# A change to a kernel

A Trainium2 kernel in Tile for eight cores. Each change is traced through the code before it is run; then its result is given, and at the end why.

## The inputs

From the reference program:

~~~python
D_MODEL = 1024
BATCH = 1
SEQ = 512
DEPTH = 2
CHUNK = 64
EPS = 1e-6
A_HEADS = 4
A_WIDTH = D_MODEL
A_HEAD_DIM = A_WIDTH // A_HEADS
CONV_WIDTH = 4
B_HEADS = 8
B_WIDTH = D_MODEL
B_HEAD_DIM = B_WIDTH // B_HEADS
SB_BLOCK = 128
POOL_WINDOWS = (2, 4, 8, 16)
C_GROUPS = len(POOL_WINDOWS)
C_WIDTH = 2 * D_MODEL
C_GROUP_DIM = C_WIDTH // C_GROUPS
N_EVEN = (DEPTH + 1) // 2
N_ODD = DEPTH // 2
EVEN_SPLITS = [A_WIDTH] * 5 + [A_HEADS] * 2 + [B_WIDTH] * 4
EVEN_IN = sum(EVEN_SPLITS)
EVEN_OUT = A_WIDTH + B_WIDTH
ODD_IN = 2 * C_WIDTH
kernel_name = "hybrid_mlstm_stickbreak_pool_trunk"
_drawn_inputs = setup_float32
def setup_float32(seed: int = 0) -> dict:
    key = jax.random.key(0)
    ks = jax.random.split(key, 14)
    f32 = jnp.float32
    x = jax.random.normal(ks[0], (BATCH, SEQ, D_MODEL), f32)
    pre_norm_g = 1.0 + 0.02 * jax.random.normal(ks[1], (DEPTH, D_MODEL), f32)
    post_norm_g = 1.0 + 0.02 * jax.random.normal(ks[2], (DEPTH, D_MODEL), f32)
    w_in_ab = jax.random.normal(ks[3], (N_EVEN, D_MODEL, EVEN_IN), f32) * D_MODEL ** -0.5
    conv_qk = jax.random.normal(ks[4], (N_EVEN, CONV_WIDTH, 2 * A_WIDTH), f32) * CONV_WIDTH ** -0.5
    bias_i = 0.1 * jax.random.normal(ks[5], (N_EVEN, A_HEADS), f32)
    bias_f = 3.0 + 3.0 * jax.random.uniform(ks[6], (N_EVEN, A_HEADS), f32)
    head_norm_g = 1.0 + 0.02 * jax.random.normal(ks[7], (N_EVEN, A_WIDTH), f32)
    w_out_ab = jax.random.normal(ks[8], (N_EVEN, EVEN_OUT, D_MODEL), f32) * EVEN_OUT ** -0.5
    w_in_c = jax.random.normal(ks[9], (N_ODD, D_MODEL, ODD_IN), f32) * D_MODEL ** -0.5
    pool_w = jax.random.normal(ks[10], (N_ODD, C_GROUPS, C_GROUP_DIM, C_GROUP_DIM), f32) * C_GROUP_DIM ** -0.5
    pool_scale = 1.0 + 0.1 * jax.random.normal(ks[11], (N_ODD, C_WIDTH), f32)
    w_out_c = jax.random.normal(ks[12], (N_ODD, C_WIDTH, D_MODEL), f32) * C_WIDTH ** -0.5
    return {"x": x, "pre_norm_g": pre_norm_g, "post_norm_g": post_norm_g,
            "w_in_ab": w_in_ab, "conv_qk": conv_qk, "bias_i": bias_i, "bias_f": bias_f,
            "head_norm_g": head_norm_g, "w_out_ab": w_out_ab,
            "w_in_c": w_in_c, "pool_w": pool_w, "pool_scale": pool_scale, "w_out_c": w_out_c}
def setup_float32(seed=0):
    import zlib
    import numpy as np
    out = dict(_drawn_inputs(seed))
    spreads = {}
    factors = {'post_norm_g': 2.75, 'bias_i': 8.0, 'head_norm_g': 4.288}
    for name, (base, spread) in spreads.items():
        noise = np.random.default_rng([zlib.crc32(name.encode()), seed]).standard_normal(out[name].shape)
        drawn = base * np.exp(spread * noise) if base else spread * noise
        out[name] = __import__('jax').numpy.asarray(drawn.astype(out[name].dtype))
    for name, factor in factors.items():
        out[name] = (out[name] * factor).astype(out[name].dtype)
    return out
def setup_inputs():
    return {k: jnp.asarray(v).astype(jnp.bfloat16) for k, v in setup_float32(0).items()}
~~~

## The kernel

This version passes the check below.

~~~python
import numpy as np
import ml_dtypes
import concourse.bass as bass
from concourse import mybir
F32 = mybir.dt.float32
BF16 = mybir.dt.bfloat16
AF = mybir.ActivationFunctionType
OP = mybir.AluOpType
ET = mybir.EngineType
GROUPS = [list(range(8))]
EPS = 1e-6
def input_shard_spec():
    return {}
def _tables():
    p = np.arange(128)
    ident = (p[:, None] == p[None, :]).astype(np.float32)
    tri = (p[:, None] <= p[None, :]).astype(np.float32)
    negstrict = -(p[:, None] > p[None, :]).astype(np.float32)
    negones = -np.ones((128, 128), np.float32)
    ones = np.ones((128, 128), np.float32)
    pair = ((p[:, None] % 32) == (p[None, :] % 32)).astype(np.float32)
    cb = np.concatenate([ident, negstrict, negones], 1)
    cf = np.concatenate([ident, tri, ones, pair], 1)
    t = np.arange(512)
    q, tt = p // 32, p % 32
    tok = lambda i, r: (r + q) * 64 + i * 32 + tt
    pool = np.zeros((4, 3, 128, 2, 128), np.float32)
    for g, w in enumerate((2, 4, 8, 16)):
        cnt = np.minimum(t + 1, w)
        d = t[None, :] - t[:, None]
        full = ((d >= 0) & (d < w)) / cnt[None, :] - (d == 0)
        for b in range(2):
            for i in range(2):
                pool[g, b, :, i, :] = full[tok(0, 4 * b)][:, tok(i, 4 * b)]
        pool[g, 2, :, 0, :] = full[tok(1, 0)][:, tok(1, 0)]
        pool[g, 2, :, 1, :] = full[tok(1, 0)][:, tok(0, 1)]
    pool = np.ascontiguousarray(np.transpose(pool, (0, 2, 1, 3, 4)).reshape(4, 128, 768))
    bf = ml_dtypes.bfloat16
    return cb.astype(bf), cf, pool.astype(bf)
def kernel(tc, ins, outs):
    nc = tc.nc
    out = outs[0]
    x = ins["x"]
    cb_np, cf_np, pool_np = _tables()
    cb_d = nc.inline_tensor(cb_np, name="cb_tab")
    cf_d = nc.inline_tensor(cf_np, name="cf_tab")
    pool_d = nc.inline_tensor(pool_np, name="pool_tab")
    pid = nc.partition_id()
    p4 = pid % 4
    with (
        tc.sbuf_pool(name="const", bufs=1) as cp,
        tc.sbuf_pool(name="wts", bufs=1) as wp,
        tc.psum_pool(name="ps", bufs=8) as pp,
        tc.manual_schedule(engines={ET.PE, ET.Activation, ET.DVE, ET.Pool, ET.SP}),
    ):
        def psum(dtype=F32, name="ps"):
            n = 512 if dtype == F32 else 1024
            return pp.tile([128, n], dtype, tag="ps", name=name)
        cb = cp.tile([128, 3 * 128], BF16, name="cb")
        cf = cp.tile([128, 4 * 128], F32, name="cf")
        ident = cb[:, 0:128]
        negstrict = cb[:, 128:256]
        negones = cb[:, 256:384]
        identf = cf[:, 0:128]
        trif = cf[:, 128:256]
        onesf = cf[:, 256:384]
        pairf = cf[:, 384:512]
        poolT = cp.tile([128, 3, 2, 128], BF16, name="poolT")
        rows_g = cp.tile([8, 128], BF16, name="rows_g")
        rows_c = cp.tile([16, 128], BF16, name="rows_c")
        rows_p = cp.tile([2, 128], BF16, name="rows_p")
        colg = cp.tile([128, 8], F32, name="colg")
        colc = cp.tile([128, 16], F32, name="colc")
        epst = cp.tile([128, 1], F32, name="epst")
        xown = cp.tile([128, 2, 256], BF16, name="xown")
        gvec = cp.tile([128, 3, 256], BF16, name="gvec")
        gate_b = cp.tile([128, 2], BF16, name="gate_b")
        hng = cp.tile([128, 256], BF16, name="hng")
        gT = cp.tile([128, 8, 2, 64], BF16, name="gT")
        h1T = cp.tile([128, 2, 8, 32], BF16, name="h1T")
        g2T = [cp.tile([128, 8, 64], BF16, name="g2T%d" % i) for i in range(2)]
        x2 = cp.tile([128, 2, 256], BF16, name="x2")
        rec1 = cp.tile([128, 8, 2, 64], BF16, name="rec1")
        rec2 = [cp.tile([128, 8, 256], BF16, name="rec2%d" % i) for i in range(2)]
        rec3 = [cp.tile([128, 8, 64], BF16, name="rec3%d" % i) for i in range(2)]
        rec4 = [cp.tile([128, 8, 256], BF16, name="rec4%d" % i) for i in range(2)]
        w_out0 = wp.tile([128, 16, 1024], BF16, name="w_out0")
        w_out1 = wp.tile([128, 16, 1024], BF16, name="w_out1")
        wpc = wp.tile([128, 8, 512], BF16, name="wpc")
        wzc = wp.tile([128, 8, 256], BF16, name="wzc")
        poolw = wp.tile([128, 4, 256], BF16, name="poolw")
        w_in_r = ins["w_in_ab"][0, :, :].rearrange("(j p) c -> p j c", p=128)
        arm = tc.tile_pool(name="arm", bufs=1)
        sp = arm.__enter__()
        hT = sp.tile([128, 8, 512], BF16, name="hT")
        xt = wp.tile([128, 4, 1024], BF16, name="xt")
        W = sp.tile([128, 8, 5, 256], BF16, name="W")
        Wv = sp.tile([128, 8, 264], BF16, name="Wv")
        def load_x(b):
            nc.sync.dma_start(out=xt[:, b, :], in_=x[0, b * 128:(b + 1) * 128, :])
        def warm(pool, func):
            t = pool.tile([128, 1], F32, tag="warm", bufs=1, name="warm")
            nc.scalar.activation(t[:], epst[:], func)
        idle = cp.tile([128, 512], BF16, name="idle")
        def keep_clock(n):
            ps = psum()
            for _ in range(n):
                nc.tensor.matmul(ps[:], lhsT=idle[:, 0:128], rhs=idle[:], start=True, stop=True)
        nc.vector.memset(idle[:], 0.0)
        keep_clock(5)
        nc.vector.memset(epst[:], EPS)
        mhalf = cp.tile([128, 1], F32, name="mhalf")
        nc.vector.memset(mhalf[:], -0.5)
        nc.scalar.dma_start(out=rows_g[:], in_=ins["pre_norm_g"][0, :].rearrange("(j p) -> j p", p=128))
        nc.sync.dma_start(out=ident, in_=cb_d[:, 0:128])
        load_x(0)
        load_x(1)
        seg0 = p4 * 256 + (pid // 4) * 5128
        nc.sync.dma_start(out=Wv[:, :, 256:264], in_=w_in_r[:, :, 5120:5128])
        nc.sync.dma_start(out=Wv[:, :, 0:256], in_=w_in_r[:, :, bass.ds(seg0 + 2048, 256)])
        load_x(2)
        load_x(3)
        for seg in (1, 0, 3):
            nc.sync.dma_start(out=W[:, :, seg, :], in_=w_in_r[:, :, bass.ds(seg0 + seg * 1024, 256)])
        nc.gpsimd.dma_start(out=cb[:, 128:384], in_=cb_d[:, 128:384])
        warm(cp, AF.Softplus)
        cctx = tc.collective(
            replica_groups=GROUPS, sems=7,
            shared_outs=[rec1[:], rec2[0][:], rec2[1][:], rec3[0][:], rec3[1][:], rec4[0][:], rec4[1][:]])
        cc = cctx.__enter__()
        def inv_sqrt(dst, src, add):
            nc.gpsimd.tensor_scalar(dst, src, add, None, OP.add)
            nc.gpsimd.tensor_tensor(dst, dst, mhalf[:, 0:1], OP.pow)
        def load_w(dst, src, k0, k1):
            nc.sync.dma_start(out=dst[:, k0:k1, :], in_=src[0, k0 * 128:k1 * 128, :].rearrange("(k p) c -> p k c", p=128))
        def fold_t(j):
            tp = psum(BF16)
            for e in range(2):
                for c in range(4):
                    o = (e * 4 + c) * 128
                    nc.tensor.transpose(tp[:, o:o + 128], wpc[:, j + e, c * 128:(c + 1) * 128], ident)
            dstv = wpT[:, :, j * 128:(j + 2) * 128].rearrange("p c (e d) -> p e c d", e=2)
            srcv = tp[:].rearrange("p (e c d) -> p e c d", e=2, c=4)
            if j % 4:
                nc.vector.tensor_copy(dstv, srcv)
            else:
                nc.scalar.copy(dstv, srcv)
        def load_late():
            nc.gpsimd.dma_start(out=poolT[:], in_=pool_d[bass.ds(pid // 2, 1), :, :].rearrange("o p f -> p (o f)"))
            nc.sync.dma_start(out=wpc[:], in_=ins["w_in_c"][0, :, bass.ds((pid // 2) * 512, 512)].rearrange("(j p) c -> p j c", p=128))
            nc.sync.dma_start(out=poolw[:], in_=ins["pool_w"][0, bass.ds(pid // 2, 1), :, bass.ds((pid % 2) * 256, 256)].rearrange("o (j p) c -> p (o j) c", p=128))
            nc.sync.dma_start(out=rows_p[:], in_=ins["pool_scale"][0, bass.ds(pid * 256, 256)].rearrange("(j p) -> j p", p=128))
            for k in range(0, 16, 4):
                load_w(w_out0, ins["w_out_ab"], k, k + 4)
            for q in range(4):
                sl = slice(32 * q, 32 * q + 32)
                cs = slice(256 * q, 256 * q + 256)
                nc.sync.dma_start(out=xown[sl, :, :], in_=x[0, bass.ds(pid * 64, 64), cs].rearrange("(i t) c -> t i c", i=2))
                nc.sync.dma_start(out=gvec[sl, 0:2, :], in_=ins["post_norm_g"][:, cs].partition_broadcast(32))
                nc.sync.dma_start(out=gvec[sl, 2, :], in_=ins["pre_norm_g"][1, cs].partition_broadcast(32))
            nc.sync.dma_start(out=wzc[:], in_=ins["w_in_c"][0, :, bass.ds(pid * 256 + 2048, 256)].rearrange("(j p) c -> p j c", p=128))
        class Start:
            def __init__(self, sp):
                self.sp = sp
                self.tp = [None] * 4
                self.r = sp.tile([128, 4], F32, name="r")
                self.rb = sp.tile([128, 2, 4, 128], BF16, tag="rb", bufs=1, name="rb")
                self.rh = sp.tile([128, 2, 4], BF16, name="rh2")
                self.rbc = sp.tile([128, 512], F32, name="rbc")
            def cols(self):
                rp = psum(BF16)
                nc.tensor.transpose(rp[:, 0:8], rows_g[:], ident[0:8, 0:8])
                nc.vector.tensor_copy(colg[:], rp[:, 0:8])
            def square(self, b):
                junk = self.sp.tile([128, 1024], BF16, tag="junk", bufs=1, name="junk")
                ss = self.sp.tile([128, 1], F32, tag="ss", bufs=4, name="ss")
                nc.scalar.activation(junk[:], xt[:, b, :], AF.Square, scale=1.0 / 32, accum_out=ss[:])
                return ss
            def recip(self, b, q):
                inv_sqrt(self.r[:, b:b + 1], q[:], EPS)
            def trans(self, b):
                tp = psum(BF16)
                for j in range(8):
                    nc.tensor.transpose(tp[:, j * 128:(j + 1) * 128], xt[:, b, j * 128:(j + 1) * 128], ident)
                self.tp[b] = tp
            def evac(self, b):
                nc.vector.tensor_tensor(
                    hT[:, :, b * 128:(b + 1) * 128], self.tp[b][:].rearrange("p (j t) -> p j t", j=8),
                    colg[:].unsqueeze(2).broadcast_to([128, 8, 128]), OP.mult)
            def row_sb(self):
                nc.vector.tensor_copy(self.rh[:, 0, :], self.r[:])
                nc.vector.tensor_tensor(self.rh[:, 1, :], self.r[:], self.rh[:, 0, :], OP.subtract)
                nc.vector.tensor_copy(self.rb[:, 0, :, :], self.rh[:, 0, :].unsqueeze(2).broadcast_to([128, 4, 128]))
                nc.vector.tensor_copy(self.rb[:, 1, :, :], self.rh[:, 1, :].unsqueeze(2).broadcast_to([128, 4, 128]))
            def row(self):
                ps = psum()
                for b in range(4):
                    for e in range(2):
                        nc.tensor.matmul(ps[:, b * 128:(b + 1) * 128], lhsT=self.rb[:, e, b, :], rhs=ident,
                                         start=(e == 0), stop=(e == 1))
                nc.scalar.copy(self.rbc[:], ps[:])
            def run(self, vproj):
                self.cols()
                keep_clock(2)
                q = [None] * 4
                for b in range(2):
                    self.trans(b)
                    q[b] = self.square(b)
                    self.evac(b)
                    self.recip(b, q[b])
                keep_clock(4)
                q[2] = self.square(2)
                q[3] = self.square(3)
                vproj(0)
                self.trans(2)
                self.evac(2)
                self.recip(2, q[2])
                vproj(1)
                self.trans(3)
                self.evac(3)
                self.recip(3, q[3])
                self.row_sb()
                vproj(2)
                vproj(3)
                self.row()
        def proj_fm(seg, cblk):
            ps = psum()
            for j in range(8):
                nc.tensor.matmul(ps[:], lhsT=W[:, j, seg, cblk * 128:(cblk + 1) * 128], rhs=hT[:, j, :], start=(j == 0), stop=(j == 7))
            return ps
        def branch_a(sp):
            nc.sync.dma_start(out=W[:, :, 4, :], in_=w_in_r[:, :, bass.ds(p4 * 256 + 4096, 256)])
            nc.gpsimd.dma_start(
                out=rows_c[:],
                in_=ins["conv_qk"][0, :, :].rearrange("k (w r) -> (k w) r", w=2)[:, bass.ds(p4 * 256, 256)].rearrange("m (j p) -> m j p", p=128))
            nc.gpsimd.dma_start(out=gate_b[:, 0:1], in_=ins["bias_i"][0, bass.ds(p4, 1)].partition_broadcast(128))
            nc.gpsimd.dma_start(out=gate_b[:, 1:2], in_=ins["bias_f"][0, bass.ds(p4, 1)].partition_broadcast(128))
            nc.gpsimd.dma_start(out=hng[:], in_=ins["head_norm_g"][0, bass.ds(p4 * 256, 256)].partition_broadcast(128))
            nc.gpsimd.dma_start(out=cf[:], in_=cf_d[:, :])
            load_late()
            V = sp.tile([128, 4, 256], BF16, tag="Va", name="V")
            ones1 = sp.tile([128, 1], BF16, name="ones1")
            nc.vector.memset(ones1[:], 1.0)
            zero1 = sp.tile([128, 1], F32, name="zero1")
            nc.vector.memset(zero1[:], 0.0)
            gt = sp.tile([128, 4, 8], F32, tag="gt", name="gt")
            st = Start(sp)
            def vproj(b):
                ps = psum()
                for j in range(8):
                    nc.tensor.matmul(ps[:, 0:264], lhsT=hT[:, j, b * 128:(b + 1) * 128], rhs=Wv[:, j, :], start=(j == 0), stop=(j == 7))
                nc.vector.tensor_scalar(gt[:, b, :], ps[:, 256:264], st.r[:, b:b + 1], None, OP.mult)
                nc.scalar.activation(V[:, b, :], ps[:, 0:256], AF.Copy, scale=st.r[:, b:b + 1])
            st.run(vproj)
            rhalf = sp.tile([128, 4], F32, name="rhalf")
            nc.vector.tensor_scalar(rhalf[:], st.r[:], 0.5, None, OP.mult)
            rp = psum(BF16)
            nc.tensor.transpose(rp[:, 0:16], rows_c[:], ident[0:16, 0:16])
            nc.vector.tensor_copy(colc[:], rp[:, 0:16])
            def sm(name, n=4):
                return sp.tile([128, n], F32, tag=name, name=name)
            ig = sm("ig"); fx = sm("fx"); spf = sm("spf"); spx = sm("spx")
            cC = sm("cC"); aa = sm("aa"); Mp = sm("Mp"); fl = sm("fl"); flr = sm("flr")
            bias32 = sm("bias32", 2)
            nc.vector.tensor_copy(bias32[:], gate_b[:])
            nc.vector.tensor_scalar(fx[:], gt[:, :, bass.ds(p4 + 4, 1)].rearrange("p b o -> p (b o)"), bias32[:, 1:2], None, OP.add)
            nc.vector.tensor_scalar(ig[:], gt[:, :, bass.ds(p4, 1)].rearrange("p b o -> p (b o)"), bias32[:, 0:1], None, OP.add)
            nc.scalar.activation(spf[:], fx[:], AF.Softplus, scale=-1.0)
            nc.vector.memset(spx[:, 0:1], 0.0)
            for b in range(1, 4):
                nc.vector.tensor_tensor(spx[:, b:b + 1], spx[:, b - 1:b], spf[:, b - 1:b], OP.add)
            qk = sp.tile([128, 4, 512], BF16, tag="qk", name="qk")
            acc = {}
            def tap(w, c, k):
                i = k * 4 + w * 2 + c
                return colc[:, i:i + 1]
            def conv_mm(w, c, after=None):
                ps = proj_fm(w, c)
                if after:
                    after()
                u = sp.tile([128, 512], F32, tag="u", bufs=2, name="u")
                nc.vector.tensor_tensor(u[:], ps[:], st.rbc[:], OP.mult)
                a = sp.tile([128, 512], F32, tag="acc", bufs=4, name="acc")
                nc.scalar.activation(a[:], u[:], AF.Copy, scale=tap(w, c, 3))
                t0 = None
                if (w, c) != (0, 1):
                    t0 = sp.tile([128, 512], F32, tag="t0", bufs=2, name="t0")
                    nc.gpsimd.tensor_scalar(t0[:], u[:], tap(w, c, 0), None, OP.mult)
                acc[w, c] = (a, u, t0)
            def conv_taps(w, c):
                a, ps, t0 = acc[w, c]
                for k in ((2, 1) if t0 else (2, 1, 0)):
                    sh = 3 - k
                    nc.vector.scalar_tensor_tensor(a[:, sh:], ps[:, 0:512 - sh], tap(w, c, k), a[:, sh:], OP.mult, OP.add)
                if t0:
                    nc.gpsimd.tensor_tensor(a[:, 3:], a[:, 3:], t0[:, 0:509], OP.add)
            def conv_act(w, c):
                nc.scalar.activation(qk[:, w * 2 + c, :], acc[w, c][0][:], AF.Silu)
            conv_mm(1, 0)
            conv_taps(1, 0)
            pc = psum()
            abw = sp.tile([128, 4, 128], F32, tag="rb", bufs=1, name="abw")
            conv_mm(1, 1, lambda: (
                nc.tensor.matmul(pc[:, 0:4], lhsT=trif, rhs=spf[:], start=True, stop=False),
                nc.tensor.matmul(pc[:, 0:4], lhsT=onesf, rhs=spx[:], start=False, stop=True),
                nc.vector.tensor_copy(cC[:], pc[:, 0:4]),
                nc.vector.tensor_tensor(aa[:], cC[:], ig[:], OP.add),
                nc.vector.tensor_copy(abw[:], aa[:].unsqueeze(2).broadcast_to([128, 4, 128]))))
            conv_taps(1, 1)
            conv_mm(0, 0)
            abc_ps = psum()
            for b in range(4):
                nc.tensor.matmul(abc_ps[:, b * 128:(b + 1) * 128], lhsT=abw[:, b, :], rhs=identf, start=True, stop=True)
            Mbc = sp.tile([128, 512], F32, tag="Mbc", name="Mbc")
            nc.vector.tensor_tensor_scan(Mbc[:], abc_ps[:], zero1[:].broadcast_to([128, 512]), 0.0, OP.max, OP.max)
            Wt = []
            for s in range(4):
                n = 512 - 128 * s
                wt = sp.tile([128, n], F32, tag="Wt%d" % s, name="wt")
                nc.scalar.activation(wt[:], Mbc[:, s * 128:], AF.Exp, bias=aa[:, s:s + 1], scale=-1.0)
                Wt.append(wt)
            conv_taps(0, 0)
            conv_mm(0, 1)
            so = sp.tile([128, 4, 256], BF16, tag="so", name="so")
            zg = sp.tile([128, 4, 256], BF16, tag="zg", name="zg")
            def oz_mm(b):
                ps = psum()
                for j in range(8):
                    nc.tensor.matmul(ps[:], lhsT=hT[:, j, b * 128:(b + 1) * 128], rhs=W[:, j, 3:5, :], start=(j == 0), stop=(j == 7))
                return ps
            def oz_act(b, ps):
                nc.scalar.activation(so[:, b, :], ps[:, 0:256], AF.Tanh, scale=rhalf[:, b:b + 1])
                nc.scalar.activation(zg[:, b, :], ps[:, 256:512], AF.Silu, scale=st.r[:, b:b + 1])
                nc.gpsimd.tensor_tensor(zg[:, b, :], zg[:, b, :], hng[:], OP.mult)
            ozp = [oz_mm(0)]
            for b in range(4):
                jk = sp.tile([128, 128], F32, tag="jk", bufs=1, name="jk")
                nc.vector.scalar_tensor_tensor(jk[:], Mbc[:, b * 128:(b + 1) * 128], 1.0, identf, OP.mult, OP.mult, accum_out=Mp[:, b:b + 1])
            nc.vector.tensor_tensor(flr[:], cC[:], Mp[:], OP.subtract)
            nc.scalar.activation(fl[:], flr[:], AF.Exp)
            conv_taps(0, 1)
            for wt in Wt:
                nc.gpsimd.affine_select(out=wt[:, 0:128], in_=wt[:, 0:128], pattern=[[1, 128]], compare_op=OP.is_ge, fill=0.0, base=0, channel_multiplier=-1)
            conv_act(1, 0)
            conv_act(1, 1)
            conv_act(0, 0)
            conv_act(0, 1)
            oz_act(0, ozp[0])
            ozp.append(oz_mm(1))
            oz_act(1, ozp[1])
            ozp.append(oz_mm(2))
            oz_act(2, ozp[2])
            ozp.append(oz_mm(3))
            oz_act(3, ozp[3])
            P = []
            for s in range(4):
                n = 512 - 128 * s
                ps = psum()
                for c in range(2):
                    nc.tensor.matmul(ps[:, 0:n], lhsT=qk[:, 2 + c, s * 128:(s + 1) * 128], rhs=qk[:, c, s * 128:], start=(c == 0), stop=(c == 1))
                pt = sp.tile([128, n], BF16, tag="P%d" % s, name="pt")
                nc.vector.scalar_tensor_tensor(pt[:], ps[:, 0:n], 0.0625, Wt[s][:], OP.mult, OP.mult)
                P.append(pt)
            keep_clock(2)
            nps = []
            def num(b):
                ps = psum()
                for s in range(b + 1):
                    nc.tensor.matmul(ps[:, 0:256], lhsT=P[s][:, (b - s) * 128:(b - s + 1) * 128], rhs=V[:, s, :], start=(s == 0), stop=(s == b))
                nps.append(ps)
            for b in range(3):
                num(b)
            pd = psum()
            for b in range(4):
                for s in range(b + 1):
                    nc.tensor.matmul(pd[:, b:b + 1], lhsT=P[s][:, (b - s) * 128:(b - s + 1) * 128], rhs=ones1[:], start=(s == 0), stop=(s == b))
            num(3)
            keep_clock(2)
            fold_t(0)
            dm = sm("dm"); dn = sm("dn"); e4 = sm("e4"); ss2 = sm("ss2"); rh = sm("rh")
            hz = []
            for b in range(4):
                ha = sp.tile([128, 256], F32, tag="ha", bufs=4, name="ha")
                nc.vector.scalar_tensor_tensor(ha[:], so[:, b, :], 1.0, nps[b][:, 0:256], OP.add, OP.mult)
                hj = sp.tile([128, 256], F32, tag="hj", bufs=1, name="hj")
                nc.scalar.activation(hj[:], ha[:], AF.Square, scale=1.0 / 16, accum_out=ss2[:, b:b + 1])
                z = sp.tile([128, 256], BF16, tag="hz", bufs=4, name="hz")
                (nc.vector if b >= 2 else nc.gpsimd).tensor_tensor(z[:], ha[:], zg[:, b, :], OP.mult)
                hz.append(z)
                if b == 1:
                    nc.vector.scalar_tensor_tensor(dm[:], pd[:, 0:4], -1.0, fl[:], OP.mult, OP.max)
                    nc.vector.tensor_tensor(dn[:], pd[:, 0:4], dm[:], OP.max)
                    nc.vector.scalar_tensor_tensor(e4[:], dn[:], 4.0 * EPS, dn[:], OP.mult, OP.mult)
            for b in range(4):
                inv_sqrt(rh[:, b:b + 1], ss2[:, b:b + 1], e4[:, b:b + 1])
                ya = sp.tile([128, 256], BF16, tag="ya", bufs=4, name="ya")
                nc.vector.tensor_scalar(ya[:], hz[b][:], rh[:, b:b + 1], None, OP.mult)
                tp = psum(BF16)
                for c in range(2):
                    nc.tensor.transpose(tp[:, c * 128:(c + 1) * 128], ya[:, c * 128:(c + 1) * 128], ident)
                src = tp[:, 0:256].rearrange("p (c s t) -> p c s t", c=2, s=2)
                dst = gT[:, 2 * b:2 * b + 2, :, :].rearrange("p s c t -> p c s t")
                if b == 3:
                    nc.vector.tensor_copy(dst, src)
                else:
                    nc.scalar.copy(dst, src)
        def branch_b(sp):
            nc.gpsimd.dma_start(out=cf[:], in_=cf_d[:, :])
            load_late()
            V = sp.tile([128, 4, 256], BF16, tag="Va", name="Vb")
            qk = sp.tile([128, 4, 512], BF16, tag="qk", name="qkb")
            sz = sp.tile([128, 2, 512], BF16, tag="sz", name="sz")
            S32 = [[None] * 4, [None] * 4]
            ZP = [[None] * 4, [None] * 4]
            SBm = [[None] * 4, [None] * 4]
            AA = [[None] * 4, [None] * 4]
            ZN = []
            st = Start(sp)
            def vproj(b):
                ps = psum()
                for j in range(8):
                    nc.tensor.matmul(ps[:, 0:256], lhsT=hT[:, j, b * 128:(b + 1) * 128], rhs=Wv[:, j, 0:256], start=(j == 0), stop=(j == 7))
                nc.scalar.activation(V[:, b, :], ps[:, 0:256], AF.Copy, scale=st.r[:, b:b + 1])
            def q_proj(h):
                ps = proj_fm(0, h)
                nc.vector.scalar_tensor_tensor(qk[:, h, :], ps[:], 128.0 ** -0.5, st.rbc[:], OP.mult, OP.mult)
            def k_proj(h):
                ps = proj_fm(1, h)
                nc.vector.tensor_tensor(qk[:, 2 + h, :], ps[:], st.rbc[:], OP.mult)
            def scores(h):
                for k in range(4):
                    n = 512 - 128 * k
                    ps = psum()
                    nc.tensor.matmul(ps[:, 0:n], lhsT=qk[:, 2 + h, k * 128:(k + 1) * 128], rhs=qk[:, h, k * 128:], start=True, stop=False, skip_group_check=True)
                    ZP[h][k] = ps
            def softplus(h):
                for k in (3, 2, 1, 0):
                    n = 512 - 128 * k
                    s32 = sp.tile([128, n], F32, tag="s32%d" % k, bufs=2, name="s32")
                    nc.scalar.activation(s32[:], ZP[h][k][:, 0:n], AF.Softplus)
                    S32[h][k] = s32
                    sb = sp.tile([128, n], BF16, tag="sb%d" % k, bufs=2, name="sb")
                    nc.gpsimd.affine_select(out=sb[:], in_=s32[:], pattern=[[1, n]], compare_op=OP.is_gt, fill=0.0, base=0, channel_multiplier=-1)
                    SBm[h][k] = sb
            def cums(h):
                for k in (3, 2, 1, 0):
                    n = 512 - 128 * k
                    ps = ZP[h][k]
                    for k2 in range(3, k, -1):
                        off = (k2 - k) * 128
                        nc.tensor.matmul(ps[:, off:n], lhsT=negones, rhs=SBm[h][k2][:], start=False, stop=False, skip_group_check=True)
                    nc.tensor.matmul(ps[:, 0:n], lhsT=negstrict, rhs=SBm[h][k][:], start=False, stop=True, skip_group_check=True)
            def sub(h):
                for k in (3, 2, 1, 0):
                    n = 512 - 128 * k
                    s32 = S32[h][k]
                    nc.vector.tensor_tensor(s32[:], ZP[h][k][:, 0:n], s32[:], OP.subtract)
            def expo(h):
                for k in (3, 2, 1, 0):
                    n = 512 - 128 * k
                    a = sp.tile([128, n], BF16, tag="A%d" % k, bufs=2, name="a")
                    nc.scalar.activation(a[:], S32[h][k][:], AF.Exp)
                    nc.gpsimd.affine_select(out=a[:, 0:128], in_=a[:, 0:128], pattern=[[1, 128]], compare_op=OP.is_gt, fill=0.0, base=0, channel_multiplier=-1)
                    AA[h][k] = a
            def attend(h):
                po = psum()
                for k in range(4):
                    nc.tensor.matmul(po[:, k * 128:512], lhsT=V[:, k, h * 128:(h + 1) * 128], rhs=AA[h][k][:], start=(k == 0), stop=(k == 3), skip_group_check=True)
                nc.vector.scalar_tensor_tensor(
                    gT[:, :, h, :], po[:].rearrange("p (s t) -> p s t", s=8), 0.5, sz[:, h, :].rearrange("p (s t) -> p s t", s=8), OP.mult, OP.mult)
            def zproj(h):
                ps = proj_fm(3, h)
                zn = sp.tile([128, 512], F32, tag="zn", bufs=2, name="zn")
                nc.vector.tensor_tensor(zn[:], ps[:], st.rbc[:], OP.mult)
                ZN.append(zn)
            def zact(h):
                th = sp.tile([128, 512], F32, tag="th", bufs=2, name="th")
                nc.scalar.activation(th[:], ZN[h][:], AF.Tanh, scale=0.5)
                nc.vector.scalar_tensor_tensor(sz[:, h, :], th[:], 1.0, ZN[h][:], OP.add, OP.mult)
            st.run(vproj)
            q_proj(0)
            k_proj(0)
            q_proj(1)
            scores(0)
            softplus(0)
            k_proj(1)
            cums(0)
            sub(0)
            scores(1)
            softplus(1)
            zproj(0)
            expo(0)
            cums(1)
            sub(1)
            zact(0)
            zproj(1)
            expo(1)
            attend(0)
            zact(1)
            attend(1)
            fold_t(0)
        wpT = xt
        with tc.If(pid >= 4) as cmp:
            with tc.tile_pool(name="arm_b", bufs=1) as sp:
                branch_b(sp)
        with cmp.Else():
            with tc.tile_pool(name="arm_a", bufs=1) as sp:
                branch_a(sp)
        arm.__exit__(None, None, None)
        with tc.tile_pool(name="tail", bufs=1) as sp:
            def alltoall(dst, src, i):
                inc = cc.remote_dma_broadcast_einops(
                    dst[:].rearrange("p r c t -> p r (c t)"), src[:].rearrange("p s c t -> p s (c t)"),
                    remote_sem=cc.sems[i], rearrange="R p S f -> S p R f")
                cc.wait_inc(cc.sems[i], inc, acquire=[dst[:]])
            def allgather(dst, src, i):
                inc = cc.remote_dma_broadcast_einops(dst[:], src, remote_sem=cc.sems[i], repeat="R p f -> S p R f")
                cc.wait_inc(cc.sems[i], inc, acquire=[dst[:]])
            def alltoall2(dst, src, i):
                inc = cc.remote_dma_broadcast_einops(dst[:], src[:], remote_sem=cc.sems[i], rearrange="R p S f -> S p R f")
                cc.wait_inc(cc.sems[i], inc, acquire=[dst[:]])
            def square(src, ss):
                jk = sp.tile([128, 256], BF16, tag="rjk", bufs=2, name="rjk")
                nc.scalar.activation(jk[:], src, AF.Square, scale=1.0 / 32, accum_out=ss)
            def pairs(src):
                ps = psum()
                n = src.shape[1]
                nc.tensor.matmul(ps[:, 0:n], lhsT=pairf, rhs=src, start=True, stop=True)
                t = sp.tile([128, n], F32, tag="prs%d" % n, bufs=2, name="prs")
                nc.vector.tensor_copy(t[:], ps[:, 0:n])
                return t[:]
            def out_proj(ps, lhs, w, ks, first, last):
                for k in ks:
                    for q in range(4):
                        nc.tensor.matmul(ps[32 * q:32 * q + 32, 0:256], lhsT=lhs(k), rhs=w[:, k, 256 * q:256 * q + 256],
                                         start=(k == first), stop=(k == last), tile_position=(0, 32 * q), skip_group_check=True)
            wf = sp.tile([128, 8, 256], BF16, name="wf")
            def fold_mm(j, es=(0, 1), ps=None):
                ps = ps or psum()
                for e in es:
                    for c in range(4):
                        nc.tensor.matmul(ps[:, 256 * e:256 * e + 256], lhsT=wpT[:, c, (j + e) * 128:(j + e + 1) * 128], rhs=poolw[:, c, :],
                                         start=(c == 0), stop=(c == 3))
                return ps
            def fold_ev(j, ps, vec):
                src = ps[:].rearrange("p (e c) -> p e c", e=2)
                if vec:
                    nc.vector.tensor_copy(wf[:, j:j + 2, :], src)
                else:
                    nc.scalar.copy(wf[:, j:j + 2, :], src)
            warm(sp, AF.Silu)
            alltoall(rec1, gT, 0)
            gate = sp.tile([1, 6], BF16, name="gate")
            nc.sync.dma_start(out=gate[:, 0:2], in_=rec1[0:1, 0, 0, 0:2])
            for k in range(0, 6, 2):
                load_w(w_out1, ins["w_out_c"], k, k + 2)
            Sx = sp.tile([128, 2], F32, name="Sx")
            for i in range(2):
                jk = sp.tile([128, 256], BF16, tag="rjk", bufs=2, name="rjk")
                nc.scalar.activation(jk[:], xown[:, i, :], AF.Square, scale=1.0 / 32, accum_out=Sx[:, i:i + 1])
            for j in range(2, 8, 2):
                fold_t(j)
            f0 = fold_mm(0)
            rp = psum(BF16)
            nc.tensor.transpose(rp[:, 0:2], rows_p[:], ident[0:2, 0:2])
            psc = sp.tile([128, 2], F32, name="psc")
            nc.vector.tensor_copy(psc[:], rp[:, 0:2])
            x1 = [sp.tile([128, 256], F32, name="x1%d" % i) for i in range(2)]
            lhs1 = [lambda k, i=i: rec1[:, k // 2, k % 2, 32 * i:32 * i + 32] for i in range(2)]
            y1 = [psum() for _ in range(2)]
            S = [sp.tile([128, 3], F32, name="S%d" % i) for i in range(2)]
            yg = [sp.tile([128, 256], F32, name="yg%d" % i) for i in range(2)]
            hy = [sp.tile([128, 256], BF16, name="hy%d" % i) for i in range(2)]
            hx = [sp.tile([128, 256], BF16, name="hx%d" % i) for i in range(2)]
            for i in range(2):
                nc.vector.tensor_tensor(hx[i][:], xown[:, i, :], gvec[:, 2, :], OP.mult)
            negx = sp.tile([128, 2], F32, name="negx")
            biasx = sp.tile([128, 2], F32, name="biasx")
            def xsums():
                ps = pairs(Sx[:])
                nc.vector.tensor_scalar(negx[:], ps, -1.0, None, OP.mult)
                nc.vector.tensor_scalar(biasx[:], ps, EPS, None, OP.add)
            def sums(i):
                square(y1[i][:, 0:256], S[i][:, 0:1])
                nc.vector.tensor_tensor(yg[i][:], y1[i][:, 0:256], gvec[:, 0, :], OP.mult)
                square(yg[i][:], S[i][:, 1:2])
                jv = sp.tile([128, 256], F32, tag="jv", bufs=1, name="jv")
                nc.vector.scalar_tensor_tensor(jv[:], yg[i][:], 2.0 / 1024, xown[:, i, :], OP.mult, OP.mult, accum_out=S[i][:, 2:3])
                nc.vector.tensor_tensor(hy[i][:], yg[i][:], gvec[:, 2, :], OP.mult)
            def norms(i, ps):
                t = sp.tile([128, 4], F32, name="t%d" % i)
                r = t[:, 0:1]
                inv_sqrt(r, ps[:, 0:1], EPS)
                nc.gpsimd.tensor_scalar(t[:, 1:2], ps[:, 1:2], r, ps[:, 2:3], OP.mult, OP.add)
                nc.gpsimd.tensor_scalar(t[:, 2:3], t[:, 1:2], r, negx[:, i:i + 1], OP.mult, OP.max)
                inv_sqrt(t[:, 3:4], t[:, 2:3], biasx[:, i:i + 1])
                dx = sp.tile([128, 128], BF16, tag="dx", bufs=2, name="dx")
                dy = sp.tile([128, 128], BF16, tag="dy", bufs=2, name="dy")
                nc.vector.tensor_scalar(dx[:], ident, t[:, 3:4], None, OP.mult)
                nc.vector.tensor_scalar(dy[:], ident, t[:, 3:4], r, OP.mult, OP.mult)
                return r, dx, dy
            def add1(i, r):
                nc.vector.scalar_tensor_tensor(x1[i][:], yg[i][:], r, xown[:, i, :], OP.mult, OP.add)
            def send1_mm(i, dx, dy):
                tp = psum()
                for f in range(2):
                    nc.tensor.matmul(tp[:, f * 128:(f + 1) * 128], lhsT=hx[i][:, f * 128:(f + 1) * 128], rhs=dx[:], start=True, stop=False)
                    nc.tensor.matmul(tp[:, f * 128:(f + 1) * 128], lhsT=hy[i][:, f * 128:(f + 1) * 128], rhs=dy[:], start=False, stop=True)
                return tp
            def send1(i, tp):
                nc.scalar.copy(
                    h1T[:, i, :, :].rearrange("p (q f) t -> p f q t", f=2),
                    tp[:, 0:256].rearrange("p (f q t) -> p f q t", f=2, q=4))
                allgather(rec2[i], h1T[:, i, :, :].rearrange("p j t -> p (j t)"), 1 + i)
            out_proj(y1[0], lhs1[0], w_out0, range(16), 0, 15)
            fold_ev(0, f0, False)
            sums(0)
            out_proj(y1[1], lhs1[1], w_out0, range(10), 0, 15)
            xsums()
            ps0 = pairs(S[0][:])
            out_proj(y1[1], lhs1[1], w_out0, range(10, 16), 0, 15)
            r0, dx0, dy0 = norms(0, ps0)
            f1 = fold_mm(2, (0,))
            tp0 = send1_mm(0, dx0, dy0)
            sums(1)
            send1(0, tp0)
            nc.sync.dma_start(out=gate[:, 2:4], in_=rec2[0][0:1, 0, 0:2])
            load_w(w_out1, ins["w_out_c"], 6, 7)
            fold_mm(2, (1,), f1)
            f2 = fold_mm(4, (0,))
            ps1 = pairs(S[1][:])
            fold_mm(4, (1,), f2)
            r1, dx1, dy1 = norms(1, ps1)
            fold_ev(2, f1, False)
            f3 = fold_mm(6)
            tp1 = send1_mm(1, dx1, dy1)
            send1(1, tp1)
            nc.sync.dma_start(out=gate[:, 4:6], in_=rec2[1][0:1, 0, 0:2])
            for k in range(7, 16, 3):
                load_w(w_out1, ins["w_out_c"], k, k + 3)
            fold_ev(4, f2, True)
            fold_ev(6, f3, True)
            add1(0, r0)
            add1(1, r1)
            szs = sp.tile([128, 2, 2, 256], F32, name="szs")
            msb = sp.tile([128, 2, 2, 256], BF16, name="msb")
            hall = [rec2[i][:].rearrange("p r (j t) -> p r j t", j=8) for i in range(2)]
            def zproj(i, c, ps, o):
                for j in range(8):
                    nc.tensor.matmul(ps[:, o:o + 256], lhsT=wzc[:, j, c * 128:(c + 1) * 128], rhs=hall[i][:, :, j, :],
                                     start=(j == 0), stop=(j == 7), skip_group_check=True)
            def mproj(i):
                ps = psum()
                for b in range(2):
                    for j in range(8):
                        for q in range(4):
                            nc.tensor.matmul(ps[32 * q:32 * q + 32, 256 * b:256 * b + 256], lhsT=hall[i][:, 4 * b + q, j, :], rhs=wf[:, j, :],
                                             start=(j == 0), stop=(j == 7), tile_position=(0, 32 * q), skip_group_check=True)
                return ps
            def pool(ps, c, i, o):
                for b in range(2):
                    m = msb[:, i, b, c * 128:(c + 1) * 128]
                    if i == 0:
                        nc.tensor.matmul(ps[:, 256 * c + 128 * b:256 * c + 128 * b + 128], lhsT=m, rhs=poolT[:, b, o, :],
                                         start=(b == 0 and c == 0), stop=False, skip_group_check=True)
                    else:
                        n = 96 if o == 0 and b == 1 else 128
                        off = 256 * c + 128 * b + (32 if o == 0 else 0)
                        nc.tensor.matmul(ps[:, off:off + n], lhsT=m, rhs=poolT[:, 2, 1 - o, 0:n],
                                         start=False, stop=True, skip_group_check=True)
            def gated(i):
                for c in range(2):
                    nc.vector.scalar_tensor_tensor(
                        g2T[i][:, :, 32 * c:32 * c + 32], pps[i][:, 256 * c:256 * c + 256].rearrange("p (r t) -> p r t", r=8),
                        psc[:, c:c + 1], szs[:, i, c, :].rearrange("p (r t) -> p r t", r=8), OP.mult, OP.mult)
                alltoall2(rec3[i], g2T[i], 3 + i)
            z0 = psum()
            for c in range(2):
                zproj(0, c, z0, 256 * c)
            nc.scalar.activation(szs[:, 0, :, :], z0[:].rearrange("p (c t) -> p c t", c=2), AF.Silu)
            m0 = mproj(0)
            nc.vector.tensor_copy(msb[:, 0, :, :], m0[:].rearrange("p (b c) -> p b c", b=2))
            m1 = mproj(1)
            for b in range(2):
                nc.scalar.copy(msb[:, 1, b, :], m1[:, 256 * b:256 * b + 256])
            pps = [psum() for _ in range(2)]
            for o in range(2):
                for c in range(2):
                    pool(pps[o], c, 0, o)
            z1 = [psum() for _ in range(2)]
            for o in range(2):
                for c in range(2):
                    pool(pps[o], c, 1, o)
            gated(0)
            zproj(1, 0, z1[0], 0)
            zproj(1, 1, z1[1], 0)
            for c in range(2):
                nc.scalar.activation(szs[:, 1, c, :], z1[c][:, 0:256], AF.Silu)
            gated(1)
            y2 = [psum() for _ in range(2)]
            lhs2 = [lambda k, i=i: rec3[i][:, k // 2, 32 * (k % 2):32 * (k % 2) + 32] for i in range(2)]
            def fin(i):
                ss = sp.tile([128, 1], F32, name="ss%d" % i)
                square(y2[i][:, 0:256], ss[:])
                y = sp.tile([128, 256], F32, tag="yf", bufs=2, name="yf")
                nc.vector.tensor_tensor(y[:], y2[i][:, 0:256], gvec[:, 1, :], OP.mult)
                return y, ss
            def send2(i, y, ss):
                ps = pairs(ss[:])
                r = sp.tile([128, 1], F32, name="rf%d" % i)
                inv_sqrt(r[:], ps, EPS)
                nc.vector.scalar_tensor_tensor(x2[:, i, :], y[:], r[:], x1[i][:], OP.mult, OP.add)
                allgather(rec4[i], x2[:, i, :], 5 + i)
            def store(i):
                for q in range(4):
                    nc.sync.dma_start(
                        out=out[0, :, 256 * q:256 * q + 256].rearrange("(r i t) c -> i t r c", r=8, i=2)[i],
                        in_=rec4[i][32 * q:32 * q + 32, :, :])
            out_proj(y2[0], lhs2[0], w_out1, range(16), 0, 15)
            f = fin(0)
            out_proj(y2[1], lhs2[1], w_out1, range(6), 0, 15)
            send2(0, *f)
            out_proj(y2[1], lhs2[1], w_out1, range(6, 16), 0, 15)
            f = fin(1)
            send2(1, *f)
            store(0)
            store(1)
        cctx.__exit__(None, None, None)
~~~

## The check

Each version is built for the chip and then run in the instruction-level simulator with its race detector on. The run must end, and the outputs must be finite and agree with the reference within bounds. A version can fail by a data race, a semaphore race, a deadlock, NaN or inf, wrong values, a read of memory that it has not written, or a refusal by the build. The simulator fills memory that was never written with NaN and refuses most reads of bytes that still belong to an earlier tile. Tile gives a tile its slot at its first write; tiles of one tag take their slots in the order in which the code first writes them, while other ready work may be reordered; a deadlock over slots is found when the kernel is built.

## Change 1, to the kernel above

~~~diff
--- before.py
+++ after.py
@@ -109,8 +109,6 @@
         nc.vector.memset(idle[:], 0.0)
         keep_clock(5)
         nc.vector.memset(epst[:], EPS)
-        mhalf = cp.tile([128, 1], F32, name="mhalf")
-        nc.vector.memset(mhalf[:], -0.5)
         nc.scalar.dma_start(out=rows_g[:], in_=ins["pre_norm_g"][0, :].rearrange("(j p) -> j p", p=128))
         nc.sync.dma_start(out=ident, in_=cb_d[:, 0:128])
         load_x(0)
@@ -123,22 +121,24 @@
         for seg in (1, 0, 3):
             nc.sync.dma_start(out=W[:, :, seg, :], in_=w_in_r[:, :, bass.ds(seg0 + seg * 1024, 256)])
         nc.gpsimd.dma_start(out=cb[:, 128:384], in_=cb_d[:, 128:384])
-        warm(cp, AF.Softplus)
+        warm(cp, AF.Sqrt)
         cctx = tc.collective(
             replica_groups=GROUPS, sems=7,
             shared_outs=[rec1[:], rec2[0][:], rec2[1][:], rec3[0][:], rec3[1][:], rec4[0][:], rec4[1][:]])
         cc = cctx.__enter__()
         def inv_sqrt(dst, src, add):
-            nc.gpsimd.tensor_scalar(dst, src, add, None, OP.add)
-            nc.gpsimd.tensor_tensor(dst, dst, mhalf[:, 0:1], OP.pow)
+            nc.scalar.activation(dst, src, AF.Sqrt, bias=add)
+            nc.vector.reciprocal(dst, dst)
         def load_w(dst, src, k0, k1):
             nc.sync.dma_start(out=dst[:, k0:k1, :], in_=src[0, k0 * 128:k1 * 128, :].rearrange("(k p) c -> p k c", p=128))
-        def fold_t(j):
+        def fold_t_mm(j):
             tp = psum(BF16)
             for e in range(2):
                 for c in range(4):
                     o = (e * 4 + c) * 128
                     nc.tensor.transpose(tp[:, o:o + 128], wpc[:, j + e, c * 128:(c + 1) * 128], ident)
+            return tp
+        def fold_t_ev(j, tp):
             dstv = wpT[:, :, j * 128:(j + 2) * 128].rearrange("p c (e d) -> p e c d", e=2)
             srcv = tp[:].rearrange("p (e c d) -> p e c d", e=2, c=4)
             if j % 4:
@@ -174,10 +174,12 @@
             def square(self, b):
                 junk = self.sp.tile([128, 1024], BF16, tag="junk", bufs=1, name="junk")
                 ss = self.sp.tile([128, 1], F32, tag="ss", bufs=4, name="ss")
-                nc.scalar.activation(junk[:], xt[:, b, :], AF.Square, scale=1.0 / 32, accum_out=ss[:])
-                return ss
+                nc.scalar.activation(junk[:], xt[:, b, :], AF.Square, accum_out=ss[:])
+                q = self.sp.tile([128, 1], F32, tag="qx", bufs=4, name="q")
+                nc.scalar.activation(q[:], ss[:], AF.Sqrt, bias=epst[:], scale=1.0 / 1024)
+                return q
             def recip(self, b, q):
-                inv_sqrt(self.r[:, b:b + 1], q[:], EPS)
+                nc.vector.reciprocal(self.r[:, b:b + 1], q[:])
             def trans(self, b):
                 tp = psum(BF16)
                 for j in range(8):
@@ -352,6 +354,7 @@
             oz_act(2, ozp[2])
             ozp.append(oz_mm(3))
             oz_act(3, ozp[3])
+            warm(sp, AF.Sqrt)
             P = []
             for s in range(4):
                 n = 512 - 128 * s
@@ -376,7 +379,7 @@
                     nc.tensor.matmul(pd[:, b:b + 1], lhsT=P[s][:, (b - s) * 128:(b - s + 1) * 128], rhs=ones1[:], start=(s == 0), stop=(s == b))
             num(3)
             keep_clock(2)
-            fold_t(0)
+            f0 = fold_t_mm(0)
             dm = sm("dm"); dn = sm("dn"); e4 = sm("e4"); ss2 = sm("ss2"); rh = sm("rh")
             hz = []
             for b in range(4):
@@ -387,12 +390,17 @@
                 z = sp.tile([128, 256], BF16, tag="hz", bufs=4, name="hz")
                 (nc.vector if b >= 2 else nc.gpsimd).tensor_tensor(z[:], ha[:], zg[:, b, :], OP.mult)
                 hz.append(z)
+                for a in {2: (0, 1), 3: (2,)}.get(b, ()):
+                    nc.scalar.activation(rh[:, a:a + 1], ss2[:, a:a + 1], AF.Sqrt, bias=e4[:, a:a + 1])
                 if b == 1:
                     nc.vector.scalar_tensor_tensor(dm[:], pd[:, 0:4], -1.0, fl[:], OP.mult, OP.max)
                     nc.vector.tensor_tensor(dn[:], pd[:, 0:4], dm[:], OP.max)
                     nc.vector.scalar_tensor_tensor(e4[:], dn[:], 4.0 * EPS, dn[:], OP.mult, OP.mult)
             for b in range(4):
-                inv_sqrt(rh[:, b:b + 1], ss2[:, b:b + 1], e4[:, b:b + 1])
+                if b == 0:
+                    nc.scalar.activation(rh[:, 3:4], ss2[:, 3:4], AF.Sqrt, bias=e4[:, 3:4])
+                if b % 2 == 0:
+                    nc.vector.reciprocal(rh[:, b:b + 2], rh[:, b:b + 2])
                 ya = sp.tile([128, 256], BF16, tag="ya", bufs=4, name="ya")
                 nc.vector.tensor_scalar(ya[:], hz[b][:], rh[:, b:b + 1], None, OP.mult)
                 tp = psum(BF16)
@@ -404,6 +412,7 @@
                     nc.vector.tensor_copy(dst, src)
                 else:
                     nc.scalar.copy(dst, src)
+            fold_t_ev(0, f0)
         def branch_b(sp):
             nc.gpsimd.dma_start(out=cf[:], in_=cf_d[:, :])
             load_late()
@@ -498,7 +507,7 @@
             attend(0)
             zact(1)
             attend(1)
-            fold_t(0)
+            fold_t_ev(0, fold_t_mm(0))
         wpT = xt
         with tc.If(pid >= 4) as cmp:
             with tc.tile_pool(name="arm_b", bufs=1) as sp:
@@ -526,9 +535,7 @@
                 ps = psum()
                 n = src.shape[1]
                 nc.tensor.matmul(ps[:, 0:n], lhsT=pairf, rhs=src, start=True, stop=True)
-                t = sp.tile([128, n], F32, tag="prs%d" % n, bufs=2, name="prs")
-                nc.vector.tensor_copy(t[:], ps[:, 0:n])
-                return t[:]
+                return ps[:, 0:n]
             def out_proj(ps, lhs, w, ks, first, last):
                 for k in ks:
                     for q in range(4):
@@ -548,7 +555,7 @@
                     nc.vector.tensor_copy(wf[:, j:j + 2, :], src)
                 else:
                     nc.scalar.copy(wf[:, j:j + 2, :], src)
-            warm(sp, AF.Silu)
+            warm(sp, AF.Sqrt)
             alltoall(rec1, gT, 0)
             gate = sp.tile([1, 6], BF16, name="gate")
             nc.sync.dma_start(out=gate[:, 0:2], in_=rec1[0:1, 0, 0, 0:2])
@@ -559,7 +566,7 @@
                 jk = sp.tile([128, 256], BF16, tag="rjk", bufs=2, name="rjk")
                 nc.scalar.activation(jk[:], xown[:, i, :], AF.Square, scale=1.0 / 32, accum_out=Sx[:, i:i + 1])
             for j in range(2, 8, 2):
-                fold_t(j)
+                fold_t_ev(j, fold_t_mm(j))
             f0 = fold_mm(0)
             rp = psum(BF16)
             nc.tensor.transpose(rp[:, 0:2], rows_p[:], ident[0:2, 0:2])
@@ -590,9 +597,9 @@
             def norms(i, ps):
                 t = sp.tile([128, 4], F32, name="t%d" % i)
                 r = t[:, 0:1]
-                inv_sqrt(r, ps[:, 0:1], EPS)
-                nc.gpsimd.tensor_scalar(t[:, 1:2], ps[:, 1:2], r, ps[:, 2:3], OP.mult, OP.add)
-                nc.gpsimd.tensor_scalar(t[:, 2:3], t[:, 1:2], r, negx[:, i:i + 1], OP.mult, OP.max)
+                inv_sqrt(r, ps[:, 0:1], epst[:])
+                nc.vector.tensor_scalar(t[:, 1:2], ps[:, 1:2], r, ps[:, 2:3], OP.mult, OP.add)
+                nc.vector.tensor_scalar(t[:, 2:3], t[:, 1:2], r, negx[:, i:i + 1], OP.mult, OP.max)
                 inv_sqrt(t[:, 3:4], t[:, 2:3], biasx[:, i:i + 1])
                 dx = sp.tile([128, 128], BF16, tag="dx", bufs=2, name="dx")
                 dy = sp.tile([128, 128], BF16, tag="dy", bufs=2, name="dy")
@@ -674,6 +681,7 @@
                         g2T[i][:, :, 32 * c:32 * c + 32], pps[i][:, 256 * c:256 * c + 256].rearrange("p (r t) -> p r t", r=8),
                         psc[:, c:c + 1], szs[:, i, c, :].rearrange("p (r t) -> p r t", r=8), OP.mult, OP.mult)
                 alltoall2(rec3[i], g2T[i], 3 + i)
+            warm(sp, AF.Silu)
             z0 = psum()
             for c in range(2):
                 zproj(0, c, z0, 256 * c)
@@ -697,6 +705,7 @@
             for c in range(2):
                 nc.scalar.activation(szs[:, 1, c, :], z1[c][:, 0:256], AF.Silu)
             gated(1)
+            warm(sp, AF.Sqrt)
             y2 = [psum() for _ in range(2)]
             lhs2 = [lambda k, i=i: rec3[i][:, k // 2, 32 * (k % 2):32 * (k % 2) + 32] for i in range(2)]
             def fin(i):
@@ -708,7 +717,7 @@
             def send2(i, y, ss):
                 ps = pairs(ss[:])
                 r = sp.tile([128, 1], F32, name="rf%d" % i)
-                inv_sqrt(r[:], ps, EPS)
+                inv_sqrt(r[:], ps, epst[:])
                 nc.vector.scalar_tensor_tensor(x2[:, i, :], y[:], r[:], x1[i][:], OP.mult, OP.add)
                 allgather(rec4[i], x2[:, i, :], 5 + i)
             def store(i):
~~~

### Trace

1. The hunks, in order.
 - `mhalf` and its memset go; the const pool loses one [128,1] tile.
 - The warm-up function becomes Sqrt. `inv_sqrt` moves from Pool add/pow to an ACT Sqrt with an AP bias, then an in-place DVE reciprocal.
 - `fold_t` splits into `fold_t_mm` (PE, PSUM tag "ps") and `fold_t_ev` (copy into `wpT`).
 - `Start.square` adds a Sqrt into a new tag "qx" (bufs=4); `recip` is a DVE reciprocal into `r`.
 - branch_a: a new `warm`; `f0` held over the `hz` loop; Sqrt per column of `rh`; reciprocals in pairs; evacuation last.
 - branch_b: the split pair, called back to back.
 - `pairs` returns PSUM instead of an SBUF copy; tag "prs…" goes.
 - Tail: warms with Sqrt, Silu and Sqrt; `norms` runs on ACT and DVE; `send2` passes `epst[:]`.

2. Names. `mhalf` was read only inside the old `inv_sqrt`, which no longer names it. The remaining callers are `norms` (twice) and `send2`, passing `epst[:]`, `biasx[:, i:i + 1]` and `epst[:]`, all [128,1] F32 APs in SBUF. No call passes the float `EPS` as bias. `fold_t` has three call sites, each rewritten. `wpT = xt` runs before either branch is called, so the closure resolves. The new loop name `a` in branch_a does not touch the `a` inside `conv_mm` or `conv_taps`, which assign their own.

3. Arithmetic in `Start`. The old form squared x/32, so its sum was sum(x²)/1024, then took (sum + EPS)^-0.5. The new form sums x² and computes `AF.Sqrt, bias=epst[:], scale=1.0 / 1024`, which is sqrt(sum/1024 + EPS); `recip` inverts it. The Trainium skill's ScalarE page gives func(scale·in + bias), so the values match. `epst` is set by `nc.vector.memset(epst[:], EPS)` before the first use. Blocks b=0..3 use four `qx` slots once each, with no reuse. `r[:, b]` is written before `vproj(b)`: recip(0) and recip(1) precede vproj(0), recip(2) precedes vproj(1), and recip(3) precedes `row_sb` and vproj(2).

4. Does any `rh` column get read before its Sqrt or before `e4`? At b=0 and b=1 the dictionary gives `()`. `e4` is written at the end of b=1. At b=2, columns 0 and 1 take `bias=e4[:, a:a + 1]`; `ss2` for them came from Squares at b=0,1. At b=3, column 2. In the second loop at b=0, column 3 takes its Sqrt, then `rh[:, 0:2]` is inverted; at b=2, `rh[:, 2:4]`. Each column is rooted once and inverted once, before the `ya` that reads it at b=0,1,2,3. The DVE/ACT handoffs are tracked tile accesses. Values stay 1/sqrt(ss2 + e4).

5. PSUM slots at the end of branch_a. First writes: nps0, nps1, nps2, pd, nps3, the keep_clock tile, f0, then tp for b=0..3. Counted simply around eight slots, these would take 0,1,2,3,4,5,6, then 7, 0, 1, 2. nps0..2 are last read by the `ha` loop, which precedes every tp in program order. `f0` sits in slot 6 until `fold_t_ev(0, f0)` on ACT; none of the four tps needs slot 6. No hold is waited on by something earlier in program order.

6. Does the delayed copy into `wpT` meet a live `xt`? All transposes and Squares of `xt` are in `st.run`, far earlier. The first reader of `wpT[:, :, 0:256]` is `f0 = fold_mm(0)` in the tail, after the branch closes. `fold_t_mm(0)` reads `wpc` and `ident`, as before, at the same point on PE.

7. Tail PSUM, where `pairs` now holds banks longer. First writes: T2,T4,T6,f0,rp,y1[0],y1[1],xs,ps0,f1,tp0,f2,ps1,f3,tp1,z0. f0 is copied by `fold_ev(0, f0, False)` before f2. y1[0] is read last in `sums(0)`, y1[1] in `sums(1)`; both precede f3 and tp1. xs is read by the two DVE instructions in `xsums`. ps0 is last read in `norms(0)` and f1 is copied by `fold_ev(2, f1, False)`, both before m0 and m1. At the end, `send2` holds one more bank beside pps, z1 and y2, at most seven. No slot cycle appears.

8. Operand legality in `norms`. `nc.vector.tensor_scalar(t[:, 1:2], ps[:, 1:2], r, ps[:, 2:3], …)` has one PSUM tensor input, an SBUF pointer scalar and a PSUM pointer scalar, both F32. The Trainium skill's PSUM page limits VectorE to one PSUM tensor input and says pointer scalars do not count. The move from Pool is what makes direct PSUM legal: no Pool instruction still takes a `pairs` result, since the calls are `xsums` (DVE), `norms` (ACT/DVE) and `send2` (ACT). Partitions all start at 0.

9. Could two engines collide on the ps0 bank? ACT reads column 0 for the Sqrt, then DVE reads columns 1 and 2. The DVE instruction also needs `r`, which comes from the reciprocal after that ACT read, so the data chain orders them. PE's write precedes both by dependence.

10. Could the Sqrt see a negative? `t[:, 2:3]` is max(t1·r, negx), with negx = -Sx, and `biasx` = Sx + EPS, so the sum is nonnegative up to rounding, and ordinarily near the mean square of x plus a norm. The clamp is the old one. `ps[:, 0:1] + EPS` and `ss2 + e4` are sums of squares. The reciprocal's input is not zero.

11. Space in branch_a, in bytes per partition. Const about 35,944; weights with `xt` 88,064; arm 8,192 + 20,480 + 4,224 = 32,896; the arm_a large tiles 52,352. That is 209,256, and about 30 small tiles at up to 32 each bring it near 210,300. The limit is about 212,992. Growth is four `qx` and one `warm`, at most 160, less 32 for `mhalf`. It fits by over 2 KiB.

12. Warm tiles. In the tail, three tiles of tag "warm", bufs=1, are written on ACT and never read, so each is releasable after its write. Functions used (Softplus, Silu, Tanh, Exp, Sqrt with fillers) need at most five table sets, below eight.

13. Removed Pool work. The data dependences of the removed add, pow and two `tensor_scalar` are carried by their ACT/DVE replacements. `allgather` and `alltoall2` keep their order and semaphore indices 1..6, and their sources are still written by tracked instructions. The engine that issues the remote sends is not printed.

14. Weighing. No step left a failure. The riskiest new access is the direct PSUM read in `norms`, closed by its chain through `r` and by the pointer-scalar allowance; next is the longer-held `f0`, closed by the slot count of step 5. The forecast is a pass.

Verdict before the run: it passes the check (chance of passing: 91 in 100).

### Result

The version passed the check.

## Why change 1 passed

A near version read memory that it had not written, or went out of bounds:

~~~text
concourse.bass_interp.WorkerFailure: Worker process crashed during simulation: 1 (exit code 1), 2 (exit code 1), 3 (exit code 1), 4 (exit code 1)
Worker 1 raised RuntimeError: Attempt to read data for sbuf tensor e4_949 (id: 151) accessed memory that's uninitialized
(The other workers' errors are in this exception's `raised`, and on stderr.)
~~~

From that version to this one:

~~~diff
--- before.py
+++ after.py
@@ -391,6 +391,6 @@
                 (nc.vector if b >= 2 else nc.gpsimd).tensor_tensor(z[:], ha[:], zg[:, b, :], OP.mult)
                 hz.append(z)
-                if b:
-                    nc.scalar.activation(rh[:, b - 1:b], ss2[:, b - 1:b], AF.Sqrt, bias=e4[:, b - 1:b])
+                for a in {2: (0, 1), 3: (2,)}.get(b, ()):
+                    nc.scalar.activation(rh[:, a:a + 1], ss2[:, a:a + 1], AF.Sqrt, bias=e4[:, a:a + 1])
                 if b == 1:
                     nc.vector.scalar_tensor_tensor(dm[:], pd[:, 0:4], -1.0, fl[:], OP.mult, OP.max)
~~~

The version could most easily have broken in branch_a, where the new Sqrt activations take `bias=e4[:, a:a + 1]` inside the `hz` loop. `e4` has one writer, the `scalar_tensor_tensor` under `if b == 1:`, which stands after the activations in the loop body.

The dictionary `{2: (0, 1), 3: (2,)}` issues nothing at b=0 and b=1, columns 0 and 1 at b=2, and column 2 at b=3. Column 3 follows in the second loop. Every read of `e4` therefore comes after its write in program order, and Tile then orders the ACT reads behind the DVE write.

The near version used `if b:` with column `b - 1`. At b=1 it read `e4[:, 0:1]` before that trip reached the writer, so no earlier write existed to depend on. Its message names that tile: `e4_949` "accessed memory that's uninitialized". The message gives no instruction, but the differing lines leave only that read.

The deciding rule comes from the code's order and the check's statement on unwritten memory: a dependence reaches only to a write already traced. The same sum of `ss2` and `e4` for `rh` in the kernel before the change was safe because `inv_sqrt(rh[:, b:b + 1], …)` ran in the second loop, after `e4`.

The trace in hindsight. The forecast was right. Step 4 decided it: it ran the dictionary for each b, placed the `e4` write at the end of b=1, and found each column rooted once after it.

The recounts agree: 209,256 bytes in step 11, and seven banks at the end.

Step 13 says the engine issuing the remote sends is not printed; step 11 estimates the small tiles. The pass settles, for the checker, the direct PSUM pointer scalar in `norms`, the space and the held `f0`. On a chip these are not run.

To carry over. When a calculation is moved earlier into a loop whose body also writes one of its operands under a trip condition, list for each trip which columns are read and whether the writer's line has already been passed.
